# A change to a kernel

A Trainium2 kernel in raw Bass. Each change is traced through the code before it is run; then its result is given, and at the end why.

## The inputs

From the reference program:

~~~python
D_MODEL = 1024
BATCH = 1
SEQ = 256
DEPTH = 1
PLE_DIM = 256
CHUNK = 128
A_GROUPS = 8
A_GROUP_DIM = D_MODEL // A_GROUPS
A_WIDTH = A_GROUPS * A_GROUP_DIM
B_HEADS = 8
B_QK_DIM = 64
B_V_DIM = 2 * B_QK_DIM
B_QK_WIDTH = B_HEADS * 2 * B_QK_DIM
B_WIDTH = B_HEADS * B_V_DIM
Q_BLOCK = 128
ROPE_THETA = 10000.0
LN_EPS = 1e-5
RMS_EPS = 1e-5
DEEPNORM_ALPHA = (2 * DEPTH) ** 0.25
DEEPNORM_BETA = (8 * DEPTH) ** -0.25
IN_SIZES = (A_WIDTH, A_WIDTH, A_WIDTH, B_QK_WIDTH, B_QK_WIDTH, B_WIDTH, B_WIDTH, D_MODEL, D_MODEL)
IN_WIDTH = sum(IN_SIZES)
IN_OFFSETS = tuple(int(o) for o in np.cumsum(IN_SIZES)[:-1])
B_V_OFFSET = 3 * A_WIDTH + 2 * B_QK_WIDTH
MLA_HEADS = 8
MLA_Q_LORA = 256
MLA_KV_LORA = 128
MLA_NOPE = 64
MLA_ROPE = 32
MLA_V = 64
MLA_QK = MLA_NOPE + MLA_ROPE
MLA_WIDTH = MLA_HEADS * MLA_V
FOX_HEADS = 8
FOX_HEAD_DIM = 64
FOX_WIDTH = FOX_HEADS * FOX_HEAD_DIM
IN_COLS = MLA_Q_LORA + MLA_KV_LORA + MLA_ROPE + 3 * FOX_WIDTH + FOX_HEADS + 2 * D_MODEL
def setup_inputs(seed=0):
    out = dict(first_inputs(seed))
    for name, value in second_inputs(seed + 1).items():
        if name != "x":
            out[name + "_2"] = value
    return out
def setup_inputs(seed=0):
    import zlib
    import numpy as np
    out = dict(_drawn_inputs(seed))
    spreads = {}
    factors = {'a_ln_g': 5.131,
     'a_ln_b': 5.83,
     'a_b_s': 2.785,
     'b_lam_k1': 8.0,
     'b_lam_q2': 8.0,
     'b_subln_g': 6.486,
     'g_mix_norm_2': 3.579,
     'g_q_lat_2': 8.0,
     'g_kv_lat_2': 6.692,
     'g_final_2': 7.84,
     'g_ffn_norm_2': 2.908}
    for name, (base, spread) in spreads.items():
        noise = np.random.default_rng([zlib.crc32(name.encode()), seed]).standard_normal(out[name].shape)
        drawn = base * np.exp(spread * noise) if base else spread * noise
        out[name] = __import__('jax').numpy.asarray(drawn.astype(out[name].dtype))
    for name, factor in factors.items():
        out[name] = (out[name] * factor).astype(out[name].dtype)
    return out
~~~

## The kernel

This version passes the check below. Parts that the changes do not touch are left out, as marked.

~~~python
from contextlib import ExitStack
import concourse.bass as bass
from concourse import mybir
F32 = mybir.dt.float32
I32 = mybir.dt.int32
F32R = mybir.dt.float32r
ALU = mybir.AluOpType
# ... lines 8 to 14 stand in the diff
ALPHA = 2.0 ** 0.25
# ... lines 16 to 18 left out
class Waits:
    def __init__(self, e):
        self.e, self.met = e, {}
    def wait_ge(self, sem, v):
        if self.met.get(sem.name, 0) < v:
            self.met[sem.name] = v
            self.e.wait_ge(sem, v)
class Events:
    def __init__(self, sem, names=()):
        self.sem, self.n, self.at = sem, 0, {}
        for name in names:
            self.add(name)
    def add(self, name):
        self.n += 1
# ... lines 33 to 40 stand in the diff
    def step(self, n):
        while self.jobs and n:
            n -= 1
            if next(self.jobs[0], self) is self:
# ... lines 45 to 65 stand in the diff
def two_blocks(nc, D, out):
    ctx = ExitStack()
    with ctx:
        def sem(name):
            return ctx.enter_context(nc.semaphore(name))
        base = -(-nc.sbuf_base // 32) * 32
        ctx.enter_context(nc.sbuf_tensor("slab", [128, (nc.sbuf_usable_end - base) // 4 - 16], F32))
        pos = [0]
        def place(name, shape, dt=F32, at=None):
            n = 4
            for q in shape[1:]:
                n *= q
            off = pos[0] if at is None else at
            if at is None:
                pos[0] += -(-n // 32) * 32
            return nc.alloc_sbuf_tensor_at(name, shape, dt, offset=base + off)
# ... lines 82 to 96 left out
        gbuf_at = pos[0]
# ... lines 98 to 104 stand in the diff
        tri = place("tri", [128, 128])
# ... lines 106 to 111 stand in the diff
        mnegr = place("mnegr", [128, 256], F32R)
        macc = place("macc", [128, 2, 512])
        mla_o = place("mla_o", [128, 2, 512])
        ex = place("ex", [128, 3, 2, 384])
# ... lines 116 to 121 stand in the diff
        assert X0 + 13 * 8192 <= X1
# ... lines 123 to 147 left out
        def half(c):
            return slice(512 * c, 512 * c + 512)
        def tok(m):
            return slice(128 * m, 128 * m + 128)
        def spread(ap, n):
            return ap.unsqueeze(len(ap.shape)).to_broadcast(list(ap.shape) + [n])
# ... lines 154 to 168 left out
        cond, nlam, subg = st[:, 8:16], st[:, 1:2], brd[:, 256:384]
# ... lines 170 to 176 left out
        loads, pieces, blocks, mods, once = [], [], {}, [], {}
# ... lines 178 to 182 left out
        def load(kind, *parts):
            loads.append((kind, parts))
# ... lines 185 to 200 stand in the diff
                mods.append([load("mod", (slice(0, 2048), 4, kn(D["w_mod"], 512 * c, 512 * c + 512)[:, k0:k0 + 4]))
                             for k0 in (0, 4)])
            elif kind in FIRST:
# ... lines 204 to 213 left out
            elif name == "aln":
                once["aln"] = load("aln", (slice(0, 1024), 0, row("a_ln_g", 1024)),
                                   (slice(1024, 2048), 0, row("a_ln_b", 1024)))
                once["wsT"] = load("wsT", (slice(0, 1024), 8, D["wsT"]))
            elif name == "ln":
                once["ln"] = load("ln", (slice(0, 1024), 0, row("ln_g", 1024)),
                                  (slice(1024, 2048), 0, row("ln_b", 1024)))
# ... lines 221 to 234 stand in the diff
        slot_sem = [sem(f"slot{j}") for j in range(NS)]
        slot_at, slot_n = [], [0] * NS
# ... lines 237 to 250 stand in the diff
            at2[name] = len(loads2)
            loads2.append((k, src))
# ... lines 253 to 276 left out
        consts_in, x_in, gb_in, gfin_in = (sem(n) for n in ("consts_in", "x_in", "gb_in", "gfin_in"))
# ... lines 278 to 287 stand in the diff
            "ln_v", "ln_a", "x2_set", "sq_a", "rt_v", "rt_a", "xn_set", "h_lo"))
# ... lines 289 to 305 left out
        pe_aux, aux_a, aux_v = Events(sem("pe_aux")), Events(sem("aux_a")), Events(sem("aux_v"))
        aux_names = []
        def aux(name, by):
            pe_aux.add(name)
            (aux_v if by == "v" else aux_a).add(name)
            aux_names.append(name)
# ... lines 312 to 319 stand in the diff
            if 1 <= s < 9:
                aux(("t", s - 1), "a")
            if s >= 2:
                aux(("o", s - 2), "v")
# ... lines 324 to 330 left out
        def aux_turn(name, by, groups=(0, 4)):
            for n, (j0, m) in enumerate((j0, m) for j0 in groups for m in range(2)):
                aux((name, m, j0), by[n % len(by)])
        HEADS_IN = {"za1": (0, 1), "ua0": (2, 3), "ua1": (4, 5), "va0": (6, 7), "va1": (8, 9)}
        MLA_IN = {"fv": (0, 1), "g0": (2, 3), "g1": (4, 5)}
# ... lines 336 to 343 stand in the diff
                aux_pair(0, s)
            for s in FOX_IN.get(name, ()):
# ... lines 346 to 360 left out
            if name == "fk":
                aux_turn("qm", "va")
                aux_turn("km", "va")
                aux("F", "v")
            if name == "g1":
                aux_turn("qf", "va")
                aux_turn("kf", "va")
# ... lines 368 to 374 stand in the diff
        aux(("sh", 0), "v")
        aux_turn("h3", "v")
        aux("rank", "v")
        aux(("sh", 1), "v")
# ... lines 379 to 393 left out
        def bank(name):
            n = pe_aux.at[name] - 1
            return PS[4 + n % 4] if n < aux_dense else PS[(n - aux_dense) % 4]
# ... lines 397 to 409 left out
        PAIR_TO = {"yaT": (L1, 0), "ybT": (L0, 0), "mT": (L1, 0), "hT": (L0, 0), "omT": (L1, 0), "ofT": (L1, 4),
                   "mT2": (L0, 0)}
        def pair_of(name, m, j0, q):
            L, k0 = PAIR_TO[name]
            return L[:, q, k0 + j0:k0 + j0 + 4, tok(m)]
        nloads = len(loads)
        npieces = len(pieces)
        def stats_at(n):
            return 16 + 16 * (n % 3)
        consts = (
            (ident[:, :], D["k_mats"][:, 0]), (tri[:, :], D["k_mats"][:, 1]),
            (stri[:, :], D["k_mats"][:, 2]), (mneg[:, :], D["k_mats"][:, 3]),
            (iota[:, :], D["k_iota"]), (cols[:, :], D["cols"]), (brd[:, :], row("small", 456)),
# ... lines 423 to 432 stand in the diff
        def over(body):
# ... lines 434 to 491 left out
        def _(e):
            w = Waits(e)
            for q in range(4):
                e.dma_start(XTF[:, 2 * q:2 * q + 2, :], D["xT"][:, 2 * q:2 * q + 2]).then_inc(xt_in[q], 16)
# ... lines 496 to 508 stand in the diff
                    w.wait_ge(x2_set, 4)
                elif kind == "pT":
                    w.wait_ge(p_hi, 1)
                    w.wait_ge(p_lo, 1)
                else:
                    name = {"wsT": ("sa", 1, 1), "qup": ("qu", 1, 1), "kvup": ("kv", 1, 1)}[kind]
                    w.wait_ge(pe_aux.sem, pe_aux.at[name])
            for i, (kind, parts) in enumerate(loads):
# ... lines 517 to 521 left out
                for cols_, rows, src in parts:
# ... lines 523 to 527 left out
                    e.dma_start(dst, src).then_inc(slot_sem[i % NS], 16)
            for i, (k, src) in enumerate(loads2):
                j = place2[i % NE]
                if i >= NE:
                    name = loads2_of[i - NE]
                    if name == "router":
                        w.wait_ge(pe_aux.sem, pe_aux.at["router"])
                    elif name in ("sg", "su"):
                        w.wait_ge(pe_aux.sem, pe_aux.at[("sh", 1)])
                    elif name == "sd":
                        w.wait_ge(sh_pe, 1)
                    elif name[0] == "d":
                        w.wait_ge(pe_aux.sem, pe_aux.at[("d", name[1] // 2, 1)])
                    else:
                        w.wait_ge(pe_aux.sem, pe_aux.at[("gu", name[1] // 2)])
# ... lines 543 to 549 stand in the diff
                    w.wait_ge(pe_w, 2 * npieces)
                    if j > 12:
                        w.wait_ge(*evacuated("wp1", 1))
                        w.wait_ge(sq2_a, 4)
                        w.wait_ge(*read(("mod", 11)))
# ... lines 555 to 560 left out
            w.wait_ge(aux_a.sem, aux_a.n)
            w.wait_ge(cnt_set, 1)
            over(ov_sync)(e)
            for m in range(2):
                w.wait_ge(res_v, 2 * m + 1)
                e.dma_start(out[tok(m), half(0)], fb[:, m, half(0)]).then_inc(outs[0], 16)
        @block.gpsimd
        def _(e):
# ... lines 569 to 571 left out
            for name in order:
                if name == "gb0":
                    i = once["wsT"]
                    w.wait_ge(slot_sem[i % NS], slot_at[i])
# ... lines 576 to 585 stand in the diff
            w.wait_ge(pe_w, 2 * npieces)
            w.wait_ge(*read(("mod", 11)))
            for i in range(NP):
                if i >= 2:
                    w.wait_ge(pe_aux.sem, pe_aux.at[("p", i - 2)])
                e.tensor_copy(two[:, i % 2, :].rearrange("p (e c) -> p e c", e=2),
                              spread(ident[0:64, 2 * i:2 * i + 2], 64)).then_inc(two_set, 1)
            w.wait_ge(pe_aux.sem, pe_aux.at[("g", NP // 4 - 1, 7)])
            e.dma_start(gfin[:, :], row("g_final_2", 1024)).then_inc(gfin_in, 16)
        @block.tensor
        def _(e):
            w = Waits(e)
            def mm(o, l, r, start, stop):
                return e.matmul(o, l, r, start=start, stop=stop)
# ... lines 600 to 602 left out
            def take(name):
                if was_in_bank(name):
                    w.wait_ge(*read(was_in_bank(name)))
                return bank(name)
            def taken(x):
                x.then_inc(pe_aux.sem, 1)
            def wait_read(*names):
                for name in names:
                    w.wait_ge(*read(name))
# ... lines 612 to 615 left out
            def turn(name, src, ready, groups=(0, 4), width=128):
                for j0 in groups:
                    for m in range(2):
                        b = take((name, m, j0))
                        ready(m, j0)
# ... lines 621 to 631 stand in the diff
                elif kind in (0, 1):
                    for f in range(4):
                        x = mm(b[:, f:f + 1], acc[:, 128 * f:128 * f + 128], ones[:, 0:1], True, True)
                else:
                    for k in range(8):
                        x = mm(b[64 * h:64 * h + 64, k:k + 1], acc.rearrange("p (q k) -> p k q", k=8)[:, k, :],
                               ones[:, 0:1], True, True)
                taken(x)
            def between(name, n):
                if n < len(HEADS_IN.get(name, ())):
                    head(HEADS_IN[name][n])
                if n < len(MLA_IN.get(name, ())):
                    pair(0, MLA_IN[name][n], QM, KMT, 96, V2)
# ... lines 645 to 660 stand in the diff
                            w.wait_ge(*evacuated(two_before[name], m))
                        for k in range(2):
                            kk = 2 * n + k
# ... lines 664 to 671 stand in the diff
            def scores(names, q, k, n):
                for u in range(2):
                    b = take(names[u])
# ... lines 675 to 706 left out
            def pair(n0, s, q, k, width, v):
# ... lines 708 to 747 left out
            wsT = slot(once["wsT"])[:, 0:1024].rearrange("p (g t) -> p g t", g=8)
# ... lines 749 to 793 left out
            for c in range(2):
                for m in range(2):
                    b = take(("kv", c, m))
                    w.wait_ge(slot_sem[ikv % NS], slot_at[ikv])
                    taken(mm(b[:, :], LT[:, 2, tok(m)], wkv[:, half(c)], True, True))
            project("fk", L0, h_ready)
            turn("qm", lambda m, j: QU[:, m, 96 * j:96 * j + 96], lambda m, j0: w.wait_ge(roped2, 2), width=96)
            turn("km", lambda m, j: KM[:, m, 96 * j:96 * j + 96], lambda m, j0: w.wait_ge(roped2, 4), width=96)
# ... lines 802 to 808 left out
            turn("qf", lambda m, j: heads(FQ, m, 66)[:, j, :], lambda m, j0: w.wait_ge(fx_set, 1), width=66)
            turn("kf", lambda m, j: heads(FK, m, 66)[:, j, :], lambda m, j0: w.wait_ge(fx_set, 1), width=66)
# ... lines 811 to 816 left out
            for name in ("of0", "of1"):
                project(name, L1[:, :, 4:8, :], l_ready("ofT"))
            turn("mT2", lambda m, j: GA2[:, m, 128 * j:128 * j + 128],
# ... lines 820 to 826 stand in the diff
            def xp_ready(m, j0):
# ... lines 828 to 960 left out
            w.wait_ge(aux_a.sem, aux_a.n)
            w.wait_ge(cnt_set, 1)
            over(ov_tensor)(e)
# ... lines 964 to 970 stand in the diff
                w.wait_ge(pe_w, 2 * blocks[name][-1] + m + 1)
            def aux_done(name):
                w.wait_ge(pe_aux.sem, pe_aux.at[name])
            def keep(name, dst, f, pre=None):
                for m in range(2):
                    if (name, m) in ev_a.at:
                        done(name, m)
# ... lines 978 to 983 stand in the diff
            def set_up():
# ... lines 985 to 991 left out
                act(cond, cols[:, 0:8], ACT.Silu).then_inc(cond_a, 1)
# ... lines 993 to 1002 left out
            def layer_norm():
                w.wait_ge(vln_v, 1)
# ... lines 1005 to 1011 stand in the diff
# ... lines 1012 to 1020 left out
            def probs(name, n, u, st0, scale, before):
                w.wait_ge(maxed, n)
# ... lines 1023 to 1031 left out
                x.then_inc(aux_a.sem, 1)
            def head(s):
# ... lines 1034 to 1036 left out
                if 1 <= s < 9:
# ... lines 1038 to 1041 left out
                    act(att[:, h % 2, 0:384], bank(("t", h))[:, 0:384], ACT.Copy).then_inc(aux_a.sem, 1)
            def pair(n0, s, scale):
# ... lines 1044 to 1048 left out
                if 1 <= s < 5:
# ... lines 1050 to 1052 left out
                    act(att[:, (n - 1) % 2, 384:768], bank(("t2", n - 1, 1))[:, 0:384], ACT.Copy).then_inc(aux_a.sem, 1)
            def between(name, n):
                if n < len(HEADS_IN.get(name, ())):
                    head(HEADS_IN[name][n])
                if n < len(MLA_IN.get(name, ())):
                    pair(0, MLA_IN[name][n], 1.0 / (96.0 ** 0.5))
# ... lines 1059 to 1076 stand in the diff
                    keep(name, dst, f, pre)
                between(name, 1 if four else 0)
            def turned(name, dst, width=128, pre=None, groups=(0, 4)):
                for j0 in groups:
# ... lines 1081 to 1083 left out
                    act(dst[0:width, j0:j0 + 4, tok(1)],
                        bank((name, 1, j0))[0:width, :].rearrange("p (j t) -> p j t", j=4), ACT.Copy).then_inc(aux_a.sem, 1)
            def rounded(name, groups=(0, 4)):
                for j0 in groups:
                    for m in range(2):
                        aux_done((name, m, j0))
                        act(pair_of(name, m, j0, 0), bank((name, m, j0))[:, :].rearrange("p (j t) -> p j t", j=4),
                            ACT.Copy).then_inc(th.sem, 1)
# ... lines 1092 to 1095 left out
            for q in range(4):
                w.wait_ge(xt_in[q], 16)
                act(L0[:, 0, 2 * q:2 * q + 2, :], XTF[:, 2 * q:2 * q + 2, :], ACT.Copy).then_inc(x_hi, 1)
# ... lines 1099 to 1131 left out
            w.wait_ge(slot_sem[i % NS], slot_at[i])
            act(pL[:, 0], slot(i)[:, 0:512].rearrange("p (k t) -> p k t", k=2), ACT.Copy).then_inc(p_hi, 1)
# ... lines 1134 to 1145 left out
            w.wait_ge(pe_w, 2 * blocks["wo1"][-1] + 2)
            for m in range(2):
                for c in range(2):
# ... lines 1149 to 1155 stand in the diff
            for n, (j0, m) in enumerate((j0, m) for j0 in (0, 4) for m in range(2)):
                tmp = rt[:, m, :].rearrange("p (j t) -> p j t", j=4)
                if m == 1:
# ... lines 1159 to 1162 left out
                    for j in range(4):
                        x = act(tmp[:, j, :], bank(("hT", m, j0))[:, 128 * j:128 * j + 128], ACT.Identity,
                                scale=Am[:, j0 + j:j0 + j + 1], bias=modcol[:, 0, j0 + j:j0 + j + 1])
                    x.then_inc(aux_a.sem, 1)
                w.wait_ge(*read(("hT", m, j0)))
                act(pair_of("hT", m, j0, 0), tmp, ACT.Copy).then_inc(th.sem, 1)
# ... lines 1169 to 1172 left out
            def fox(name, buf):
                project(name)
                done(name, 1)
                act(heads(buf, 1, 66)[:, :, 0:64], PS[bank_of[name] + 1][:, :].rearrange("p (h d) -> p h d", d=64),
                    ACT.Copy).then_inc(ev_a.sem, 1)
# ... lines 1178 to 1187 left out
            act(FT, FT, ACT.Exp, scale=-1.0).then_inc(own_a, 1)
# ... lines 1189 to 1208 left out
            for c in range(2):
                project(f"wp{c}")
                for m in range(2):
# ... lines 1212 to 1217 stand in the diff
            w.wait_ge(rt2_v, 3)
            act(xp[:, 1, :].rearrange("p (k f) -> p f k", k=8), R[:, 1, :].rearrange("p (f k) -> p f k", k=8), ACT.Copy,
                scale=st[:, 71:72]).then_inc(xp_a, 1)
            w.wait_ge(xp_v, 1)
            for j0 in (0, 4):
                aux_done(("h3T", 1, j0))
                for j in range(4):
                    x = act(ht3[:, j0 + j, tok(1)], bank(("h3T", 1, j0))[:, 128 * j:128 * j + 128], ACT.Identity,
                            scale=Af[:, j0 + j:j0 + j + 1], bias=modcol[:, 2, j0 + j:j0 + j + 1])
                x.then_inc(aux_a.sem, 1)
            aux_done("router")
            act(SC, bank("router")[:, 0:128].rearrange("p (m e) -> p m e", m=2), ACT.Sigmoid).then_inc(aux_a.sem, 1)
            aux_done(("sh", 0))
            act(sh_[:, 0, 0:256], bank(("sh", 0))[:, 0:256], ACT.Silu).then_inc(silu_a, 1)
            for j0 in (0, 4):
                for m in range(2):
                    aux_done(("h3", m, j0))
                    act(h3hl[:, 0, m, 128 * j0:128 * j0 + 512], bank(("h3", m, j0))[:, :], ACT.Copy).then_inc(th.sem, 1)
            aux_done(("sh", 1))
            act(sh_[:, 1, 0:256], bank(("sh", 1))[:, 0:256], ACT.Silu).then_inc(silu_a, 1)
            for m in range(2):
                aux_done(("sT", m))
                act(sh_[:, m, 512:768], bank(("sT", m))[:, 0:256], ACT.Copy).then_inc(aux_a.sem, 1)
# ... lines 1241 to 1251 left out
            for i in range(NP):
# ... lines 1253 to 1260 left out
                for c in range(2):
                    aux_done(("d", i, c))
                    w.wait_ge(*((comb, 2 * i) if i else (sh_pe, 1)))
                    act(yy[:, 0, half(c)], bank(("d", i, c))[:, :], ACT.Copy).then_inc(th.sem, 1)
# ... lines 1265 to 1277 left out
            for m in range(2):
                w.wait_ge(res_v, 2 * m + 2)
                e.dma_start(out[tok(m), half(1)], fb[:, m, half(1)]).then_inc(outs[1], 16)
            for q in range(2):
                w.wait_ge(outs[q], 32)
# ... lines 1283 to 1289 stand in the diff
            def tsc(o, a, s1, s2, op0, op1):
                return e.tensor_scalar(o, a, s1, s2, op0, op1) if op1 is not None else e.tensor_scalar(o, a, s1, None, op0)
            def stt(o, a, s, b, op0, op1):
                return e.scalar_tensor_tensor(out=o, in0=a, scalar=s, in1=b, op0=op0, op1=op1)
            def mine(x):
                own[0] += 1
                x.then_inc(own_v, 1)
            def wait_mine():
                w.wait_ge(own_v, own[0])
            def done(name, m):
                w.wait_ge(pe_w, 2 * blocks[name][-1] + m + 1)
            def aux_done(name):
                w.wait_ge(pe_aux.sem, pe_aux.at[name])
            def tables(base_, pcol, fcol, nf, q):
# ... lines 1304 to 1306 left out
                an, kk, k2, r, c, v = (trig[:, i, 0:n2] for i in range(6))
# ... lines 1308 to 1346 left out
            def set_up():
# ... lines 1348 to 1360 left out
                tsc(nlam, st[:, 6:7], -LAM_INIT, None, ALU.add, None).then_inc(lam_v, 1)
# ... lines 1362 to 1368 left out
                x.then_inc(masks_set, 1)
# ... lines 1370 to 1375 stand in the diff
            def rope(dst, src, m, nf, nh, base_):
# ... lines 1377 to 1409 left out
            def rope_all(src, base_, name, pre):
# ... lines 1411 to 1415 left out
                for m in range(2):
                    x = yield from rope(heads(ROT, m, 64), heads(src, m, 64), m, 32, 16, base_)
# ... lines 1418 to 1446 stand in the diff
                if kind in (2, 5):
                    o = GATES[:, 0 if kind == 2 else 1, half(h)]
                    w.wait_ge(gb_in, 16)
                    x = tt(o, b[:, :], o, ALU.add)
                elif kind in (0, 1):
                    x = tt(modcol[:, kind, 4 * h:4 * h + 4], b[:, 0:4], cols[:, 8 + 8 * kind + 4 * h:12 + 8 * kind + 4 * h],
                           ALU.add)
                else:
                    j, p = kind - 1, slice(64 * h, 64 * h + 64)
                    x = tt(modcol[p, j, :], b[p, 0:8], cols[p, 8 + 8 * j:16 + 8 * j], ALU.add)
                x.then_inc(aux_v.sem, 1)
            def maxes(names, st0, scale):
                for u, name in enumerate(names):
# ... lines 1460 to 1469 left out
                    x.then_inc(maxed, 1)
# ... lines 1471 to 1493 left out
            def pair(n0, s, scale):
# ... lines 1495 to 1515 left out
            def between(name, n):
                if n < len(HEADS_IN.get(name, ())):
                    head(HEADS_IN[name][n])
                if n < len(MLA_IN.get(name, ())):
                    pair(0, MLA_IN[name][n], 1.0 / (96.0 ** 0.5))
# ... lines 1521 to 1536 stand in the diff
                    for m in range(2):
                        evac(m, PS[bank_of[name] + m][:, :])
                between(name, 1 if four else 0)
            def layer_norm(lg, lb):
                i = once["aln"]
                w.wait_ge(slot_sem[i % NS], slot_at[i])
# ... lines 1543 to 1553 left out
                wait_mine()
# ... lines 1555 to 1561 stand in the diff
                o16 = oo.rearrange("p (h d) -> p h d", d=128)
# ... lines 1563 to 1570 left out
                tsc(ssq, ssq, 1.0 / 128, 1e-5, ALU.mult, ALU.add).then_inc(hn_v, 1)
# ... lines 1572 to 1659 left out
            def ple(c):
# ... lines 1661 to 1697 left out
            il = once["ln"]
            lg, lb = slot(il)[:, 0:1024], slot(il)[:, 1024:2048]
            w.wait_ge(slot_sem[il % NS], slot_at[il])
            for m in range(2):
# ... lines 1702 to 1704 left out
                tsc(st[:, 76 + m:77 + m], st[:, 73 + 2 * m:74 + 2 * m], 1e-5, None, ALU.add, None).then_inc(ln_v, 1)
                mine(stt(R[:, m, :], R[:, m, :], st[:, 72 + 2 * m:73 + 2 * m], lg, ALU.subtract, ALU.mult))
            for m in range(2):
                w.wait_ge(ln_a, m + 1)
                mine(e.reciprocal(st[:, 78 + m:79 + m], st[:, 76 + m:77 + m]))
                wait_mine()
# ... lines 1711 to 1717 stand in the diff
                mine(tt(v, st[:, 64 + 2 * m:65 + 2 * m], st[:, 65 + 2 * m:66 + 2 * m], ALU.add))
                wait_mine()
                tsc(v, v, 1.0 / 1024, 1e-6, ALU.mult, ALU.add).then_inc(v_sem, 1)
                w.wait_ge(a_sem, m + 1)
                post(e.reciprocal(st[:, 70 + m:71 + m], v))
            for m in range(2):
# ... lines 1724 to 1726 left out
                tsc(XN[:, m, :], R[:, m, :], st[:, 70 + m:71 + m], None, ALU.mult, None).then_inc(xn_set, 1)
            for j0 in (0, 4):
                for m in range(2):
# ... lines 1730 to 1740 left out
                    tt(pair_of("hT", m, j0, 1), tmp, pair_of("hT", m, j0, 0).bitcast(F32), ALU.subtract).then_inc(h_lo, 1)
# ... lines 1742 to 1845 left out
            w.wait_ge(*read(("mod", 9)))
# ... lines 1847 to 1853 left out
            def wp(c):
                def evac(m, b):
                    o, s = R[:, m, half(c)], B(1)[:, m, half(c)]
                    done(f"wp{c}", m)
                    tt(s, b, GATES[:, 0, half(c)], ALU.mult).then_inc(ev_v.sem, 1)
                    w.wait_ge(*evacuated(f"wp{c}", m))
                    tt(o, o, s, ALU.add).then_inc(r2_set, 1)
# ... lines 1861 to 1867 stand in the diff
                x.then_inc(rt2_v, 1)
            root(0, rt2_v, rt2_a, mine)
            wait_mine()
            tsc(xp[:, 0, :].rearrange("p (k f) -> p f k", k=8), R[:, 0, :].rearrange("p (f k) -> p f k", k=8),
# ... lines 1872 to 2084 left out
~~~

## The check

Each version is built for the chip and then run in the instruction-level simulator with its race detector on. The run must end, and the outputs must be finite and agree with the reference within bounds. A version can fail by a data race, a semaphore race, a deadlock, NaN or inf, wrong values, a read of memory that it has not written, or a refusal by the build. The simulator fills memory that was never written with NaN and refuses most reads of bytes that still belong to an earlier tile.

## Change 1, to the kernel above

~~~diff
--- before.py
+++ after.py
@@ -8,7 +8,7 @@
 ACT = mybir.ActivationFunctionType
 AX = mybir.AxisListType
 NS = 6
-NH = 3
+NH = 6
 NE = 15
 NP = 32
 LAM_INIT = 0.8 - 0.6
@@ -33,8 +33,8 @@
         self.at[name] = self.n
         return self.n
 class Side:
-    def __init__(self, mods):
-        self.mods, self.jobs, self.over, self.begun, self.loads = mods, [], set(), [], set()
+    def __init__(self):
+        self.jobs, self.over = [], set()
     def add(self, gen):
         self.jobs.append(gen)
         return gen
@@ -45,21 +45,6 @@
                 self.over.add(self.jobs.pop(0))
     def finish(self, gen):
         while gen not in self.over:
-            self.step(1)
-    def finish_mod(self, c):
-        self.finish(self.begun[c])
-    def free(self, i):
-        self.loads.add(i)
-    def of_mod(self, c):
-        for i in self.mods[c]:
-            for _ in range(4):
-                yield
-            self.free(i)
-    def before_piece(self, i, mod_steps=None):
-        while len(self.begun) < len(self.mods) and self.mods[len(self.begun)][0] < i:
-            c = len(self.begun)
-            self.begun.append(self.add(mod_steps(c) if mod_steps else self.of_mod(c)))
-        while any(q <= i - NS and q not in self.loads for pair in self.mods for q in pair):
             self.step(1)
 def kn(w, a, b):
     return w[:, a:b].rearrange("(k p) n -> p k n", p=128)
@@ -98,7 +83,8 @@
         gbuf = place("gbuf", [128, 2, 1024])
         X0 = pos[0]
         ring = place("ring", [128, NS, 2048])
-        hl = place("hl", [128, NH, 2, 1024], F32R)
+        hl = place("hl", [128, NH, 1024], F32R)
+        rlo = place("rlo", [128, NS, 2048], F32R, at=X0)
         L0, L1 = (place(f"L{i}", [128, 2, 8, 256], F32R) for i in range(2))
         X1 = pos[0]
         bs = place("bs", [128, 6, 2048])
@@ -106,6 +92,7 @@
         mneg = place("mneg", [128, 128])
         invf = place("invf", [128, 48])
         posi = place("posi", [128, 4], I32)
+        trig_at = pos[0]
         trig = place("trig", [128, 6, 64])
         cs = place("cs", [128, 6, 64])
         identr = place("identr", [128, 128], F32R)
@@ -116,6 +103,7 @@
         pos_att = pos[0]
         att = place("att", [128, 2, 768])
         assert base + pos[0] <= nc.sbuf_usable_end
+        condb = place("condb", [128, 8, 32], at=trig_at)
         pL = place("pL", [128, 2, 2, 256], F32R, at=pos_att)
         K = 1024
         ring2 = place("ring2", [128, 3, 2048], at=X0)
@@ -185,16 +173,19 @@
             return len(loads) - 1
         def slot(i):
             return ring[:, i % NS, :]
-        def add_pieces(name, i, view, width, nk):
+        def in_slot(buf, i):
+            return buf[:, i % NS, :]
+        def add_pieces(name, i, width, nk, view):
             for q in range(nk // 2):
                 blocks.setdefault(name, []).append(len(pieces))
-                pieces.append((i, view[:, 2 * q:2 * q + 2, :], width))
+                raw, low = (view(in_slot(buf, i))[:, 2 * q:2 * q + 2, :] for buf in (ring, rlo))
+                pieces.append((i, raw, width, low))
         def add_weights(name, W, a, k0, width=512):
             i = load("weights", (slice(0, 4 * width), 4, kn(W, a, a + width)[:, k0:k0 + 4]))
-            add_pieces(name, i, slot(i)[:, 0:4 * width].rearrange("p (k n) -> p k n", k=4), width, 4)
+            add_pieces(name, i, width, 4, lambda s: s[:, 0:4 * width].rearrange("p (k n) -> p k n", k=4))
         for name in ("v0 v1 q0 q1 m0 k0 k1 m1 za0 za1 m2 ua0 ua1 m3 va0 va1 m4 aln gb0 gb1 zb0 m5 zb1 m6 ga0 m7 ga1 "
-                     "pg0 pg1 ple ba0 ba1 bb0 bb1 wo0 wo1 ln c0 fq up fk m8 fv m9 g0 g1 m10 g2 m11 g3 om0 om1 "
-                     "of0 of1 wp0 wp1").split():
+                     "pg0 pg1 ple ba0 ba1 bb0 bb1 wo0 wo1 ln c0 fq up fk m8 fv m9 g0 g1 m10 g2 g3 om0 om1 "
+                     "of0 of1 wp0 wp1 m11").split():
             kind, c = name.rstrip("0123456789"), name[-1]
             if kind == "m":
                 c = int(name[1:])
@@ -221,14 +212,14 @@
             elif name == "ple":
                 once["pT"] = load("pT", (slice(0, 512), 2, D["pT"]))
                 i = load("weights", (slice(0, 2048), 2, kn(D["w_ple"], 0, 1024)))
-                v = slot(i).rearrange("p (k n) -> p k n", k=2)
-                add_pieces("ple0", i, v[:, :, 0:512], 512, 2)
-                add_pieces("ple1", i, v[:, :, 512:1024], 512, 2)
+                for c in range(2):
+                    add_pieces(f"ple{c}", i, 512, 2,
+                               lambda s, c=c: s.rearrange("p (k n) -> p k n", k=2)[:, :, 512 * c:512 * c + 512])
             elif name == "c0":
                 for k0 in (0, 4):
                     i = load("weights", (slice(0, 416), -4, kn(W2, 0, 416)[:, k0:k0 + 4]),
                              (slice(416, 424), -4, kn(W2, 1952, 1960)[:, k0:k0 + 4]))
-                    add_pieces("c0", i, slot(i)[:, 0:4 * 424].rearrange("p (k n) -> p k n", k=4), 424, 4)
+                    add_pieces("c0", i, 424, 4, lambda s: s[:, 0:4 * 424].rearrange("p (k n) -> p k n", k=4))
             elif name == "up":
                 once["qup"] = load("qup", (slice(0, 1536), 2, kn(D["w_q_up_2"], 0, 768)))
                 once["kvup"] = load("kvup", (slice(0, 1024), 0, D["w_kv_up_2"]))
@@ -237,14 +228,12 @@
         for i, (_, parts) in enumerate(loads):
             slot_n[i % NS] += 16 * len(parts)
             slot_at.append(slot_n[i % NS])
-        last_piece = {i: g for g, (i, _, _) in enumerate(pieces)}
+        last_piece = {i: g for g, (i, *_) in enumerate(pieces)}
         order = [name for name in blocks]
         bank_of = {name: 2 * (n % 2) for n, name in enumerate(order)}
         two_before = {name: order[n - 2] if n > 1 else None for n, name in enumerate(order)}
         def hi_of(g):
-            return hl[:, g % NH, 0, 0:2 * pieces[g][2]].rearrange("p (k n) -> p k n", k=2)
-        def lo_of(g):
-            return hl[:, g % NH, 1, 0:2 * pieces[g][2]].rearrange("p (k n) -> p k n", k=2)
+            return hl[:, g % NH, 0:2 * pieces[g][2]].rearrange("p (k n) -> p k n", k=2)
         place2 = [(len(loads) + q) % NS for q in range(NS)] + [11, 12, 6, 7, 8, 9, *range(13, NE), 10]
         loads2, at2 = [], {}
         def load2(name, k, src):
@@ -278,10 +267,10 @@
         xt_in = [sem(f"xt_in{q}") for q in range(4)]
         outs = [sem("outs0"), sem("outs1")]
         ones_set, x_hi, x_lo, masks_set = (sem(n) for n in ("ones_set", "x_hi", "x_lo", "masks_set"))
-        hi, lo_v, lo_g, pe_w = (sem(n) for n in ("hi", "lo_v", "lo_g", "pe_w"))
+        hi, lo, pe_w, condb_set = (sem(n) for n in ("hi", "lo", "pe_w", "condb_set"))
         own_v, own_a = sem("own_v"), sem("own_a")
         lam_v, lam_a, cond_a, ang_v, sin_a = (sem(n) for n in ("lam_v", "lam_a", "cond_a", "ang_v", "sin_a"))
-        mac, roped, maxed, prob = (sem(n) for n in ("mac", "roped", "maxed", "prob"))
+        roped, maxed, prob = (sem(n) for n in ("roped", "maxed", "prob"))
         ws_set, va_n, ya_set, yb_set, hn_a, hn_v = (sem(n) for n in ("ws_set", "va_n", "ya_set", "yb_set", "hn_a", "hn_v"))
         vln_v, vln_a, p_hi, p_lo, merged, merged2 = (sem(n) for n in ("vln_v", "vln_a", "p_hi", "p_lo", "merged", "merged2"))
         ln_v, ln_a, x2_set, sq_a, rt_v, rt_a, xn_set, h_lo = (sem(n) for n in (
@@ -312,8 +301,9 @@
         def read(name):
             ev = aux_v if name in aux_v.at else aux_a
             return ev.sem, ev.at[name]
-        MOD_SUM = {"k1": [0], "za1": [1], "va0": [2], "gb0": [3], "gb1": [4], "ga0": [5], "pg0": [6], "ple0": [7],
-                   "g0": [8], "g1": [9], "om0": [10]}
+        MOD_IN = {"k1": [0], "za1": [1], "ua1": [2], "va1": [3], "gb0": [4], "zb1": [5], "ga0": [6], "pg0": [7],
+                  "fv": [8], "g0": [9], "g2": [10]}
+        MOD_LATE = [11]
         def aux_head(s):
             if s < 8:
                 aux(("s", s, 0), "a"), aux(("s", s, 1), "a")
@@ -336,8 +326,8 @@
         FOX_IN = {"g2": (0, 1), "g3": (2, 3), "om0": (4,), "om1": (5,)}
         AFTER = {"k1": "qT", "za0": "kT", "zb1": "yaT", "pg1": "ybT", "bb1": "mT", "of1": "mT2"}
         for name in order:
-            for c in MOD_SUM.get(name, ()):
-                aux(("mod", c), "v")
+            for c in MOD_IN.get(name, ()):
+                aux(("mp", c), "a"), aux(("mod", c), "v")
             for s in HEADS_IN.get(name, ()):
                 aux_head(s)
             for s in MLA_IN.get(name, ()):
@@ -368,7 +358,8 @@
                 aux_turn("omT", "v", (0,))
             if name == "om1":
                 aux_turn("ofT", "v", (0,))
-        aux(("mod", 11), "v")
+        for c in MOD_LATE:
+            aux(("mp", c), "a"), aux(("mod", c), "v")
         aux_dense = len(aux_names)
         aux_turn("h3T", "va")
         aux("router", "a")
@@ -423,10 +414,25 @@
             (invf[:, :], row("k_invf", 48)), (posi[:, :], D["pos"]),
         )
         loads2_of = list(at2)
+        def freed_by(i):
+            kind = loads[i][0]
+            if kind == "weights":
+                return last_piece[i] + 1
+            if kind == "mod":
+                c = [i in pair for pair in mods].index(True)
+                return next((blocks[name][0] for name in MOD_IN if c in MOD_IN[name]), npieces)
+            after = {"aln": "gb0", "wsT": "gb0", "pT": "ga1", "ln": "wo1", "qup": "fq", "kvup": "fq"}[kind]
+            return blocks[after][-1] + 1
+        ready_with, at_piece = [], 0
+        for g in range(npieces):
+            first = at_piece
+            while at_piece < min(g + NH, npieces) and all(
+                    freed_by(q) <= g for q in range(pieces[at_piece][0] - NS + 1)):
+                at_piece += 1
+            assert at_piece > g + 1 or g == npieces - 1, g
+            ready_with.append(range(first, at_piece))
         def ahead_by(name):
-            return [[q for q in (range(3) if g == 0 else (g + 2,)) if q < npieces] for g in blocks[name]]
-        def ahead(name):
-            return [q for qs in ahead_by(name) for q in qs]
+            return [ready_with[g] for g in blocks[name]]
         wg_, wu_, wd_ = (ring2[:, q, :] for q in range(3))
         wgk_, wuk_ = (v.rearrange("p (k n) -> p k n", k=8) for v in (wg_, wu_))
         wdk_ = wd_.rearrange("p (k n) -> p k n", k=2)
@@ -496,13 +502,10 @@
             def freed(i):
                 kind = loads[i][0]
                 if kind == "weights":
-                    g = last_piece[i]
-                    w.wait_ge(hi, g + 1)
-                    w.wait_ge(lo_v, g // 2 + 1)
-                    w.wait_ge(lo_g, (g + 1) // 2)
+                    w.wait_ge(pe_w, 2 * last_piece[i] + 2)
                 elif kind == "mod":
                     c = [i in pair for pair in mods].index(True)
-                    w.wait_ge(mac, 2 * c + mods[c].index(i) + 1)
+                    w.wait_ge(pe_aux.sem, pe_aux.at[("mp", c)])
                 elif kind == "aln":
                     w.wait_ge(va_n, 2)
                 elif kind == "ln":
@@ -543,7 +546,7 @@
                 elif j < 6:
                     freed(max(q for q in range(nloads) if q % NS == j))
                 elif j < 9:
-                    w.wait_ge(pe_w, 2 * max(g for g in range(npieces) if g % NH == j - 6) + 2)
+                    w.wait_ge(pe_w, 2 * max(g for g in range(npieces) if g % NH in (2 * j - 12, 2 * j - 11)) + 2)
                 elif j in (11, 12):
                     w.wait_ge(pe_w, 2 * blocks["of1"][-1] + 2)
                 else:
@@ -576,10 +579,6 @@
                     v = slot(i)[:, 0:1024].rearrange("p (g t) -> p g t", g=8)
                     e.affine_select(out=v, in_=v, compare_op=ALU.is_ge, fill=0.0, base=0, pattern=[[0, 8], [1, 128]],
                                     channel_multiplier=-1).then_inc(ws_set, 1)
-                for g in ahead(name):
-                    if g % 2:
-                        w.wait_ge(hi, g + 1)
-                        e.tensor_tensor(lo_of(g), pieces[g][1], hi_of(g).bitcast(F32), ALU.subtract).then_inc(lo_g, 1)
                 if name == "gb1":
                     w.wait_ge(ya_set, 2)
                     e.dma_start(B(0), D["x"]).then_inc(x_in, 16)
@@ -621,11 +620,19 @@
                         for j in range(4):
                             x = tr(b[0:width, 128 * j:128 * j + 128], src(m, j0 + j))
                         taken(x)
+            def mod_part(c):
+                b = take(("mp", c))
+                w.wait_ge(condb_set, 1)
+                for h, i in enumerate(mods[c]):
+                    w.wait_ge(slot_sem[i % NS], slot_at[i])
+                    for k in range(4):
+                        x = mm(b[32 * k:32 * k + 32, :], condb[:, 4 * h + k, :], slot(i)[:, half(k)], h == 0, h == 1)
+                taken(x)
             def mod_sum(c):
                 kind, h = c // 2, c % 2
                 acc = macc[:, h, :]
                 b = take(("mod", c))
-                w.wait_ge(mac, 2 * c + 2)
+                wait_read(("mp", c))
                 w.wait_ge(ones_set, 1)
                 if kind in (2, 5):
                     x = mm(b[:, :], ones[:, :], acc, True, True)
@@ -645,16 +652,13 @@
                 if n < len(FOX_IN.get(name, ())):
                     pair(4, FOX_IN[name][n], QM, KMT, 66, FV)
             def project(name, L, ready):
-                for c in MOD_SUM.get(name, ()):
-                    mod_sum(c)
+                for c in MOD_IN.get(name, ()):
+                    mod_part(c)
                 ps = blocks[name]
                 for n, g in enumerate(ps):
                     w.wait_ge(hi, g + 1)
-                    if g % 2:
-                        w.wait_ge(lo_g, (g + 1) // 2)
-                    else:
-                        w.wait_ge(lo_v, g // 2 + 1)
-                    hi_g, lo_g_ = hi_of(g), lo_of(g)
+                    w.wait_ge(lo, g + 1)
+                    hi_g, lo_g = hi_of(g), pieces[g][3]
                     for m in range(2):
                         o = PS[bank_of[name] + m][:, 0:pieces[g][2]]
                         if n == 0 and two_before[name]:
@@ -664,8 +668,11 @@
                             ready(m, kk)
                             mm(o, L[:, 0, kk, tok(m)], hi_g[:, k, :], kk == 0, False)
                             mm(o, L[:, 1, kk, tok(m)], hi_g[:, k, :], False, False)
-                            x = mm(o, L[:, 0, kk, tok(m)], lo_g_[:, k, :], False, kk == 2 * len(ps) - 1)
+                            x = mm(o, L[:, 0, kk, tok(m)], lo_g[:, k, :], False, kk == 2 * len(ps) - 1)
                         x.then_inc(pe_w, 1)
+                    if n == 0:
+                        for c in MOD_IN.get(name, ()):
+                            mod_sum(c)
                     if n == 1 and len(ps) == 4:
                         between(name, 0)
                 between(name, 1 if len(ps) == 4 else 0)
@@ -820,7 +827,9 @@
                  lambda m, j0: w.wait_ge(merged2, 2 * (j0 // 4) + m + 1))
             for name in ("wp0", "wp1"):
                 project(name, L0, l_ready("mT2"))
-            mod_sum(11)
+            for c in MOD_LATE:
+                mod_part(c)
+                mod_sum(c)
             w.wait_ge(*evacuated("wp1", 1))
             for name in aux_names[aux_dense - 4:aux_dense]:
                 w.wait_ge(*read(name))
@@ -964,7 +973,7 @@
         @block.scalar
         def _(e):
             w = Waits(e)
-            side = Side(mods)
+            side = Side()
             def act(o, i, f, **kw):
                 return e.activation(o, i, f, **kw)
             def done(name, m):
@@ -978,6 +987,11 @@
                         if pre:
                             aux_done(pre)
                         act(dst(m), PS[bank_of[name] + m][:, 0:pieces[blocks[name][0]][2]], f).then_inc(ev_a.sem, 1)
+            def mod_part(c):
+                aux_done(("mp", c))
+                if c > 1:
+                    aux_done(("mod", c - 2))
+                act(macc[:, c % 2, :], bank(("mp", c))[:, :], ACT.Copy, scale=1.0 / 32).then_inc(aux_a.sem, 1)
             def idle(n):
                 for _ in range(n):
                     yield
@@ -1005,7 +1019,6 @@
                 act(st[:, 68:70], st[:, 68:70], ACT.Sqrt).then_inc(vln_a, 1)
                 for _ in range(4):
                     yield
-                side.free(once["aln"])
             def head_norm():
                 aux_done(("yaT", 1, 4))
                 w.wait_ge(*read(("o", 7)))
@@ -1059,18 +1072,18 @@
                 if n < len(FOX_IN.get(name, ())):
                     pair(4, FOX_IN[name][n], 0.125)
             def project(name, dst=None, f=ACT.Copy, pre=None):
-                for c in MOD_SUM.get(name, ()):
-                    side.finish_mod(c)
                 four = len(blocks[name]) == 4
                 for n, gs_ in enumerate(ahead_by(name)):
                     for g in gs_:
-                        i, view, _ = pieces[g]
-                        side.before_piece(i)
+                        i, view, *_ = pieces[g]
                         w.wait_ge(slot_sem[i % NS], slot_at[i])
                         if g >= NH:
                             w.wait_ge(pe_w, 2 * (g - NH) + 2)
                         act(hi_of(g), view, ACT.Copy).then_inc(hi, 1)
                         side.step(STEPS)
+                    if n == 0:
+                        for c in MOD_IN.get(name, ()):
+                            mod_part(c)
                     if n == 1 and four:
                         between(name, 0)
                 if dst:
@@ -1149,7 +1162,6 @@
                     w.wait_ge(x2_set, 2 * m + c + 1)
                     act(XN[:, m, half(c)], R[:, m, half(c)], ACT.Square,
                         accum_out=st[:, 64 + 2 * m + c:65 + 2 * m + c]).then_inc(sq_a, 1)
-            side.free(once["ln"])
             for m in range(2):
                 w.wait_ge(rt_v, m + 1)
                 act(st[:, 68 + m:69 + m], st[:, 68 + m:69 + m], ACT.Sqrt).then_inc(rt_a, 1)
@@ -1212,6 +1224,8 @@
                     w.wait_ge(r2_set, 2 * c + m + 1)
                     act(B(1)[:, m, half(c)], R[:, m, half(c)], ACT.Square,
                         accum_out=st[:, 64 + 2 * m + c:65 + 2 * m + c]).then_inc(sq2_a, 1)
+            for c in MOD_LATE:
+                mod_part(c)
             for m in range(2):
                 w.wait_ge(rt2_v, m + 1)
                 act(st[:, 68 + m:69 + m], st[:, 68 + m:69 + m], ACT.Sqrt).then_inc(rt2_a, 1)
@@ -1283,7 +1297,7 @@
         @block.vector
         def _(e):
             w = Waits(e)
-            side = Side(mods)
+            side = Side()
             own = [0]
             def tt(o, a, b, op):
                 return e.tensor_tensor(o, a, b, op)
@@ -1370,6 +1384,8 @@
                 yield
                 yield from tables(0, 0, 0, 32, True)
                 yield from tables(4, 2, 32, 16, False)
+                w.wait_ge(cond_a, 1)
+                e.tensor_copy(condb[:, :, :], spread(cond, 32)).then_inc(condb_set, 1)
             def turns(base_, m, nf, nh):
                 v = cs[:, base_, 0:2 * nf].rearrange("p (m f) -> p m f", m=2)[:, m, :]
                 return v.unsqueeze(1).to_broadcast([128, nh, nf])
@@ -1418,29 +1434,7 @@
                     x.then_inc(roped, 1)
                     w.wait_ge(roped, m + (1 if name == "q" else 3))
                     yield
-            def mod_steps(c):
-                acc = macc[:, c % 2, :]
-                for h, i in enumerate(mods[c]):
-                    v = slot(i).rearrange("p (k n) -> p k n", k=4)
-                    w.wait_ge(slot_sem[i % NS], slot_at[i])
-                    for k in range(4):
-                        if h == k == 0:
-                            w.wait_ge(cond_a, 1)
-                            if c > 1:
-                                aux_done(("mod", c - 2))
-                            x = tsc(acc, v[:, 0, :], cond[:, 0:1], None, ALU.mult, None)
-                        else:
-                            w.wait_ge(mac, 2 * c + h)
-                            wait_mine()
-                            x = stt(acc, v[:, k, :], cond[:, 4 * h + k:4 * h + k + 1], acc, ALU.mult, ALU.add)
-                        if k < 3:
-                            mine(x)
-                        else:
-                            x.then_inc(mac, 1)
-                        yield
-                    side.free(i)
             def mod_sum(c):
-                side.finish_mod(c)
                 kind, h = c // 2, c % 2
                 b = bank(("mod", c))
                 aux_done(("mod", c))
@@ -1521,16 +1515,15 @@
                 if n < len(FOX_IN.get(name, ())):
                     pair(4, FOX_IN[name][n], 0.125)
             def project(name, evac=None):
-                for c in MOD_SUM.get(name, ()):
-                    mod_sum(c)
                 four = len(blocks[name]) == 4
                 for n, gs_ in enumerate(ahead_by(name)):
                     for g in gs_:
-                        side.before_piece(pieces[g][0], mod_steps)
-                        if g % 2 == 0:
-                            w.wait_ge(hi, g + 1)
-                            tt(lo_of(g), pieces[g][1], hi_of(g).bitcast(F32), ALU.subtract).then_inc(lo_v, 1)
+                        w.wait_ge(hi, g + 1)
+                        tt(pieces[g][3], pieces[g][1], hi_of(g).bitcast(F32), ALU.subtract).then_inc(lo, 1)
                         side.step(STEPS)
+                    if n == 0:
+                        for c in MOD_IN.get(name, ()):
+                            mod_sum(c)
                     if n == 1 and four:
                         between(name, 0)
                 if evac:
@@ -1555,7 +1548,6 @@
                 for m in range(2):
                     stt(VA[:, m, :], VA[:, m, :], st[:, 70 + m:71 + m], lb, ALU.mult, ALU.add).then_inc(va_n, 1)
                     yield
-                side.free(i)
             def head_norm():
                 oo, sq_ = OO.rearrange("p m n -> p (m n)"), UA.rearrange("p m n -> p (m n)")
                 zz = ZG.rearrange("p m n -> p (m n)")
@@ -1711,7 +1703,6 @@
                 for c in range(2):
                     o = R[:, m, half(c)]
                     stt(o, o, st[:, 78 + m:79 + m], lb[:, half(c)], ALU.mult, ALU.add).then_inc(x2_set, 1)
-            side.free(il)
             mine(stt(Am, modcol[:, 1, :], 1.0, cols[:, 48:56], ALU.add, ALU.mult))
             def root(m, v_sem, a_sem, post):
                 v = st[:, 68 + m:69 + m]
@@ -1861,7 +1852,8 @@
                 return evac
             for c in range(2):
                 project(f"wp{c}", wp(c))
-            mod_sum(11)
+            for c in MOD_LATE:
+                mod_sum(c)
             w.wait_ge(pe_w, 2 * npieces)
             w.wait_ge(sq2_a, 4)
             def then3(x):
~~~

### Trace

1. Hunks in diff order.
 - `NH` 3 to 6. `Side` loses `mods`, `begun`, `loads`, `finish_mod`, `free`, `of_mod`, `before_piece`.
 - `hl` becomes `[128, NH, 1024]`; `rlo` (F32R) lies at `X0` over `ring`; `condb` lies at `trig_at` over `trig`.
 - `add_pieces` takes a view function; pieces carry a fourth entry. `m11` moves to the end of the loads.
 - Semaphores: `lo_v`, `lo_g`, `mac` go; `lo`, `condb_set` come. Aux names `("mp", c)` come, and `MOD_IN`/`MOD_LATE` replace `MOD_SUM`.
 - `freed_by` and `ready_with` set the lookahead; `freed` waits on PE counts; the `j < 9` wait is re-indexed.
 - GpSimd loses its subtractions. TensorE gains `mod_part`. ScalarE gains the copy into `macc`. VectorE does every subtraction and writes `condb`.

2. Space. Old `hl` per partition: 3*2*1024*4 = 24576 bytes. New: 6*1024*4 = 24576. `rlo` has the shape of `ring`, and `ring` is the next unaliased placement after `X0 = pos[0]`, so each `rlo` slot covers the same `ring` slot. `condb` is 8*32*4 = 1024 bytes inside the 1536 of `trig`. No allocation grows.

3. In-place low part. `tt(pieces[g][3], pieces[g][1], hi_of(g).bitcast(F32), ALU.subtract)` writes exactly its first input's bytes. Could ScalarE still be reading them? `w.wait_ge(hi, g + 1)` precedes it. The Trainium skill's VectorE page warns about partial overlap in two-port modes; this overlap is exact, and it gives `tensor_tensor` no such mode. TensorE waits `hi` and `lo` at g+1. The slot is reloaded after `pe_w >= 2*last_piece+2`, which implies both earlier accesses. The view functions are called inside `add_pieces`, and the `ple` lambda binds `c=c`, so no late binding spoils a slice.

4. `hl` reuse. Piece 6 writes index 0 after `pe_w >= 2`, both matmul groups of piece 0. VectorE's read of that `hl` finished before `lo`, hence before TensorE. In the second phase slot j=6 covers old `hl` bytes 0 to 8191, now indices 0 and 1: `(2 * j - 12, 2 * j - 11)` = (0, 1). For j=8 it gives (4, 5). Right.

5. Arithmetic of `mod_part`. Load "mod" holds four rows of 512; `slot(i)[:, half(k)]` is row k. `condb[:, 4*h+k, :]` is [128, 32], output `b[32k:32k+32, :]`, 512 fp32 columns, one bank. k gives columns 0, 32, 64, 96, which the Trainium skill's TensorE page lists as column-tile positions. `start` is true for h=0 on each quadrant. Could the k=1 start wipe k=0? The skill's PSUM page says `first_mm` clears only the quadrants written, so h=1 still accumulates on all four. Each quadrant holds 32 equal rows; the copy scales by 1/32, and summing 128 partitions with `ones` gives 32/32 of the four partial sums. The value is unchanged.

6. `macc`. ScalarE overwrites `macc[:, c % 2]` after `aux_done(("mod", c - 2))`, TensorE's last read of that half. TensorE's `mod_sum` waits `read(("mp", c))`. The single increment on the eighth matmul suffices, since matmuls complete in program order.

7. Aux counts. In a block the names run mp, mod, then heads or pairs. TensorE: `mod_part`, piece 0, `mod_sum`, piece 1, `between`. ScalarE and VectorE do theirs after n==0 and before `between` at n==1. All blocks in `MOD_IN` have four pieces, `ple0` being gone from the table. The counts match.

8. Lookahead by hand. Loads: v0..q1 are 0 to 7, m0 8-9, k0 10-11, k1 12-13, m1 14-15, za0 16-17, za1 18-19, m2 20-21, ua0 22-23. m1 waits ("mp", 0) at the start of k1; m2 waits ("mp", 1) at the start of za1. A ua0 piece needs loads 0..16 freed, which includes m1, freed at za1[0]. At za1's last piece ua0 is ready, so `at_piece > g + 1` holds. Middle: gb0 (36) needs 0..30, m3 freed at va1[0]. ga0 (48) needs m5's load 42, freed at zb1[0]. pg1 (56) needs m7's 50, freed at pg0[0]. End: m11a's slot predecessor is of0 (wp0 and wp1 take two loads each, of0 and of1 one each). No cycle appears among loads, pieces and mod parts.

9. Removed forced stepping. Could `condb_set` never come? TensorE waits it at k1, while VectorE blocks in `mod_sum(0)` after k1's n==0. VectorE must have run `set_up` to its end by then. Up to five pieces of lookahead past k1[0] give about 25 trips of `side.step(STEPS)`, first in the queue unless other jobs precede. `STEPS` and most yields are in omitted lines, so this margin cannot be computed; it stays an open risk. Its wait on `cond_a` is met by the Silu in ScalarE's own `set_up`, stepped at the same piece rate.

10. Same question for `aln`: zb0's load 40 needs `va_n >= 2` by gb1[0]. The table names `gb0` as the block after which it is free. Whether VectorE finishes `layer_norm` between gb0 and gb1 stands in omitted lines. `pT`, `ln`, `qup`, `kvup` are likewise consumed in main code at named points.

11. `condb` over `trig`. VectorE writes it after both `tables` calls on its own queue. A ScalarE Sin still reading `trig` would race unless `tables` waits `sin_a` at its end; that body is omitted. No printed later line uses `trig`.

12. GpSimd. Its `hi` waits vanish, so the DMA into `B(0)` hangs on `ya_set >= 2` alone, a late VectorE point after head outputs. The later `two` writes still wait all `pe_w` and `read(("mod", 11))`. No printed conflict follows.

13. Late end. TensorE runs `mod_part(11)`, `mod_sum(11)` after wp1; ScalarE copies after its Square work, VectorE then sums. None waits on second-phase loads. Ring slots holding m11 reload after ("mp", 11), and the four-bank drain before the next phase includes mp and mod 11.

14. Forecast. The riskiest new access is the in-place `rlo` write, closed by `w.wait_ge(hi, g + 1)` before it and `w.wait_ge(pe_w, 2 * last_piece[i] + 2)` before reload. Space, quadrants, values, counts and lookahead close. What remains is the set-up timing for `condb_set` (deadlock), whether `va_n` is reached by gb1 (deadlock) and, less, the `trig` overlap (race), none shown to fail. A pass is the more likely result.

Verdict before the run: it passes the check (chance of passing: 70 in 100).

### Result

The version passed the check.

## Why change 1 passed

A near version deadlocked:

~~~text
DeadlockException: Deadlock detected!
simulate(): machine quiescent with 17 timeline(s) still parked — deadlock:
  core 0 I-1179: parked on SemWait { wait: SyncWait { sync_type: semaphore, id: 208, ant_name: Some("aux_v"), wait_mode: sem_ge_imm, wait_value: Some(4), wait_reg: None }, receive_overhead_ns: 12 }
  core 0 I-151: parked on SemWait { wait: SyncWait { sync_type: semaphore, id: 206, ant_name: Some("pe_aux"), wait_mode: sem_ge_imm, wait_value: Some(11), wait_reg: None }, receive_overhead_ns: 0 }
[cut]
~~~

From that version to this one:

~~~diff
--- before.py
+++ after.py
@@ -428,5 +428,5 @@
             first = at_piece
             while at_piece < min(g + NH, npieces) and all(
-                    freed_by(q) <= g for q in range(pieces[at_piece][0] % NS, pieces[at_piece][0], NS)):
+                    freed_by(q) <= g for q in range(pieces[at_piece][0] - NS + 1)):
                 at_piece += 1
             assert at_piece > g + 1 or g == npieces - 1, g
~~~

The weakest place is the lookahead table. One sync loop issues `loads` in order, so a load waits behind any earlier load whose slot is still held. The passing test `range(pieces[at_piece][0] - NS + 1)` asks that every earlier slot owner be freed.

The near version tested only `range(pieces[at_piece][0] % NS, pieces[at_piece][0], NS)`, the piece's own slot. Take ua0's first piece, 32, in load 22. Its own predecessors end at load 16, `freed_by` 26, so at g=27 (limit 27+6=33) piece 32 is admitted. But load 20, m2, queues ahead and needs m1's slot, freed by `("mp", 1)` at za1. ScalarE then awaits load 22 and VectorE awaits `hi`, both still inside za0's `project`, before reading the kT banks. TensorE cannot take the bank for `("mp", 1)`.

The message likely fits: counting mp0, mod0, four qT, four kT puts `("mp", 1)` at `pe_aux` 11, the value I-151 awaits, and the first kT read at `aux_v` 4, awaited by I-1179. Under the passing test m1's `freed_by` is `blocks["za1"][0]` = 28, so piece 32 waits until g=28, after kT. The rule comes from the code's issue order; the message confirms a deadlock.

The trace in hindsight. The forecast was right. Step 8 decided it: it worked the ua0 case through m1, freed at za1's first piece, the very case that the near version breaks, though it did not say that the in-order load queue is the reason for testing every earlier load. Step 9 left open whether `condb_set` is reached, step 10 whether `va_n` is reached by gb1, and step 11 whether a Sin still reads `trig`; all three rested on left-out lines. The simulated run settles that none deadlocked or raced there; a chip run is not run.

To carry over. When a change lets engines run ahead over a ring filled by one in-order load loop, check that a piece is admitted only once the slots of all earlier queued loads, not just its own, can be freed by work already passed.
